# A change to a kernel

A Trainium2 kernel in raw Bass. Each change is traced through the code before it is run; then its result is given, and at the end why.

## The inputs

From the reference program:

~~~python
D_MODEL = 1024
BATCH = 1
SEQ = 256
DEPTH = 2
N_META = 16
D_FF = 2816
NORM_EPS = 1e-6
RET_HEADS = 4
RET_DK = 128
RET_DV = 128
RET_CHUNK = 128
GDN_HEADS = 4
GDN_DK = 128
GDN_DV = 128
GDN_CONV = 4
GDN_CHUNK = 64
GDN_QKV = 2 * GDN_HEADS * GDN_DK + GDN_HEADS * GDN_DV
SWA_HEADS = 8
SWA_KV_HEADS = 2
SWA_DH = 64
SWA_WINDOW = 128
SB_HEADS = 8
SB_DH = 64
ATT_BLOCK = 128
AB_WIDTHS = (RET_HEADS * RET_DK, RET_HEADS * RET_DK, RET_HEADS * RET_DV, RET_HEADS * RET_DV,
             GDN_QKV, GDN_HEADS * GDN_DV, GDN_HEADS, GDN_HEADS)
AB_IN = 2 * RET_HEADS * RET_DK + 2 * RET_HEADS * RET_DV + GDN_QKV + GDN_HEADS * GDN_DV + 2 * GDN_HEADS
AB_OUT = RET_HEADS * RET_DV + GDN_HEADS * GDN_DV
CD_WIDTHS = (SWA_HEADS * SWA_DH, SWA_KV_HEADS * SWA_DH, SWA_KV_HEADS * SWA_DH,
             SB_HEADS * SB_DH, SB_HEADS * SB_DH, SB_HEADS * SB_DH)
CD_IN = SWA_HEADS * SWA_DH + 2 * SWA_KV_HEADS * SWA_DH + 3 * SB_HEADS * SB_DH
_drawn_inputs = setup_inputs
def setup_inputs(seed: int = 0) -> dict:
    key = jax.random.key(seed)
    ks = jax.random.split(key, 16)
    f32 = jnp.float32
    n_even = (DEPTH + 1) // 2
    n_odd = DEPTH // 2
    def dense(k, shape, fan_in):
        return jax.random.normal(k, shape, f32) * fan_in ** -0.5
    x = jax.random.normal(ks[0], (BATCH, SEQ, D_MODEL), f32)
    meta_tokens = jax.random.normal(ks[1], (N_META, D_MODEL), f32)
    norm_gains = 1.0 + 0.01 * jax.random.normal(ks[2], (DEPTH, 6, D_MODEL), f32)
    ffn_w_gate = dense(ks[3], (DEPTH, 2, D_MODEL, D_FF), D_MODEL)
    ffn_w_up = dense(ks[4], (DEPTH, 2, D_MODEL, D_FF), D_MODEL)
    ffn_w_down = dense(ks[5], (DEPTH, 2, D_FF, D_MODEL), D_FF)
    ab_w_in = dense(ks[6], (n_even, D_MODEL, AB_IN), D_MODEL)
    ab_conv_w = dense(ks[7], (n_even, GDN_CONV, GDN_QKV), GDN_CONV)
    ab_a_log = jnp.log(jax.random.uniform(ks[8], (n_even, GDN_HEADS), f32, 1.0, 16.0))
    dt = jnp.exp(jax.random.uniform(ks[9], (n_even, GDN_HEADS), f32, math.log(1e-3), math.log(1e-1)))
    ab_dt_bias = dt + jnp.log(-jnp.expm1(-dt))
    ab_out_norm = 1.0 + 0.01 * jax.random.normal(ks[10], (n_even, GDN_DV), f32)
    ab_w_out = dense(ks[11], (n_even, AB_OUT, D_MODEL), AB_OUT)
    cd_w_in = dense(ks[12], (n_odd, D_MODEL, CD_IN), D_MODEL)
    cd_sinks = jax.random.normal(ks[13], (n_odd, SWA_HEADS), f32)
    cd_w_out = dense(ks[14], (n_odd, CD_OUT, D_MODEL), CD_OUT)
    return {"x": x, "meta_tokens": meta_tokens, "norm_gains": norm_gains,
            "ffn_w_gate": ffn_w_gate, "ffn_w_up": ffn_w_up, "ffn_w_down": ffn_w_down,
            "ab_w_in": ab_w_in, "ab_conv_w": ab_conv_w, "ab_a_log": ab_a_log, "ab_dt_bias": ab_dt_bias,
            "ab_out_norm": ab_out_norm, "ab_w_out": ab_w_out,
            "cd_w_in": cd_w_in, "cd_sinks": cd_sinks, "cd_w_out": cd_w_out}
def setup_inputs(seed=0):
    import zlib
    import numpy as np
    out = dict(_drawn_inputs(seed))
    spreads = {}
    factors = {'ab_out_norm': 8.0, 'cd_sinks': 8.0}
    for name, (base, spread) in spreads.items():
        noise = np.random.default_rng([zlib.crc32(name.encode()), seed]).standard_normal(out[name].shape)
        drawn = base * np.exp(spread * noise) if base else spread * noise
        out[name] = __import__('jax').numpy.asarray(drawn.astype(out[name].dtype))
    for name, factor in factors.items():
        out[name] = (out[name] * factor).astype(out[name].dtype)
    return out
~~~

## The kernel

This version passes the check below. Parts that the changes do not touch are left out, as marked.

~~~python
from contextlib import ExitStack
import concourse.bass as bass
from concourse import mybir
import numpy as np
F32 = mybir.dt.float32
F32R = mybir.dt.float32r
ALU = mybir.AluOpType
ACT = mybir.ActivationFunctionType
AX = mybir.AxisListType
P = 128
N_META = 16
SEQ = 256
T = N_META + SEQ
D = 1024
KD = D // P
# ... lines 16 to 18 left out
CB = 256
# ... lines 20 to 22 left out
NPAIR = FF // CB
NBLK = D // CB
THIRDS = ((0, 8), (8, 15), (15, 22))
NT = len(THIRDS)
NDOWN = NBLK * NT
LAST_ROWS = ((0, 4), (4, 8), (8, 12), (12, 16), (16, 19), (19, 22))
# ... lines 29 to 35 left out
AB_CHUNKS = AB_IN // CB
# ... lines 37 to 40 left out
TAIL = 32
TP = 2 * P + TAIL
N_MASKS = 8
UPPER, UPPER32, LOWER, LOWER32, DIAG16, MERGE = 0, 1, 2, 3, 4, 5
TOK = [(0, P), (P, P), (2 * P, T - 2 * P)]
AB_FIRST = {"rq": 0, "rk": 512, "rv": 1024, "rg": 1536, "gq": 2048, "gk": 2560, "gv": 3072, "gz": 3584}
AB_ROLE = [("gk", 0), ("gk", 1), ("rv", 0), ("rv", 1), ("gq", 0), ("gq", 1), ("gv", 0), ("gv", 1),
           ("rk", 0), ("rk", 1), ("rq", 0), ("rq", 1), ("rg", 0), ("rg", 1), ("gz", 0), ("gz", 1)]
AB_BANK = (0, 2, 4, 0, 2, 0, 2, 0, 2, 0, 2, 0, 2, 0, 0, 0)
AB_CONV = (0, 1, 4, 5, 6, 7)
# ... lines 51 to 55 left out
AB_SPLITS = 3
PAIR_SWAP = [lane ^ 1 for lane in range(32)]
HS, DH = 8, 64
WINDOW = 128
NEG = -1e30
SB_TILES = [(0, 0), (P, P), (T - P, 2 * P)]
SBW = sum(T - q0 for _, q0 in SB_TILES)
CD_ORDER = [3, 5, 4, 6, 2, 0, 1, 7, 8]
CD_BANK = (0, 2, 4, 0, 2, 0, 2, 2, 2)
# ... lines 65 to 97 left out
        self.engine, self.sem, self.n = engine, sem, 0
# ... lines 99 to 102 left out
def build(nc, a, c, out):
# ... lines 104 to 114 left out
    def sem(name):
        return ctx.enter_context(nc.semaphore(name))
    with ctx:
# ... lines 118 to 122 left out
        yT = sb("yT", [KD, T])
        u_hi = sb("u_hi", [KD, T], F32R)
        u_lo = sb("u_lo", [KD, T], F32R)
# ... lines 126 to 128 left out
        ident = sb("ident", [P])
# ... lines 130 to 163 left out
        beta9 = sb("beta9", [9])
# ... lines 165 to 189 left out
        dmat = sb("dmat", [9, P])
# ... lines 191 to 194 left out
        XX = sb("XX", [2, 9, P])
        r_place = place[0]
        R = sb("R", [9, P])
        ba_f = at("ba_f", [P, T], F32, r_place)
        off_diag = at("off_diag", [P, 8, P], F32, r_place)
# ... lines 200 to 209 left out
        w1 = dN
        s_decayed = R[:, 0:HG, :]
        ktail, vnew, S = PP[:, 0, 0:8, :], PP[:, 1, 0:HG, :], PP[:, 1, HG:2 * HG, :]
        O = gv[:, :, :].rearrange("p h t -> p (h t)").rearrange("p (n c) -> p n c", c=P)
        place[0] = scratch
        sbq = sb("sbq", [HS // 2, T])
        sbk = sb("sbk", [HS // 2, T])
# ... lines 217 to 221 left out
        before = sb("before", [SBW])
# ... lines 223 to 234 left out
        ps = ctx.enter_context(nc.psum_tensor("ps", [P, 8, BANK], F32))
# ... lines 236 to 292 left out
        s_evac = sem("ab_chunk_scaled")
# ... lines 294 to 296 left out
        s_csilu = sem("conv_silu_done")
        s_gsilu = sem("ab_gate_silu_done")
        s_rot = sem("rotated")
# ... lines 300 to 306 left out
        s_attn = sem("ret_scores_decayed")
# ... lines 308 to 314 left out
        s_mhi = sem("mixed_hi_ready")
        s_mlo = sem("mixed_lo_ready")
# ... lines 317 to 328 left out
        s_qkd = sem("qk_decayed")
        s_A = sem("A_ready")
        s_AT = sem("A_transposed")
        s_ATc = sem("A_transposed_copied")
# ... lines 333 to 337 left out
        s_iload = sem("block_inverses_loaded")
        s_gdec = sem("qk_inputs_decayed")
        s_vT = sem("v_transposed")
# ... lines 341 to 347 stand in the diff
        s_w2 = sem("merge_products")
        s_T = sem("merge_done")
        s_ks = sem("k_state_ready")
        s_rhs = sem("rhs_ready")
        s_vn = sem("v_new_ready")
        s_vnc = sem("v_new_copied")
# ... lines 354 to 375 left out
        s_woc = sem("window_out_copied")
# ... lines 377 to 387 left out
        UNITS = 4
# ... lines 389 to 396 left out
            n, keys = unit_shape(u)
            return probs[:, u % 2, 0:n * keys].rearrange("p (n c) -> p n c", c=keys)
# ... lines 399 to 404 stand in the diff
            return masks[:, n:n + 1, :].to_broadcast([P, count, P])
        subs, n, f = [], 0, 0
# ... lines 407 to 411 left out
        def rows(n):
            for kind, b, _, _ in subs:
                if b <= n < b + SIZES[kind]:
                    if b + SIZES[kind] == n_chunks and n - b >= 2 * NPAIR:
                        k0, k1 = LAST_ROWS[(n - b - 2 * NPAIR) % len(LAST_ROWS)]
                        return 2 * (k1 - k0)
                    if kind == "ffn" and n - b >= 2 * NPAIR:
                        k0, k1 = THIRDS[(n - b - 2 * NPAIR) % NT]
# ... lines 420 to 432 left out
        def rstd_two(slot, tok=slice(0, T)):
            return rstd[:, slot:slot + 1, tok].to_broadcast([P, 2, tok.stop - tok.start])
        def two(b, tok=slice(0, T)):
# ... lines 436 to 443 left out
        def _(sp):
# ... lines 445 to 451 left out
            for k, (kind, b, layer, f) in enumerate(subs):
# ... lines 453 to 489 left out
                if kind == "ab":
                    w_in = a["ab_w_in"][0].rearrange("(k p) c -> p k c", p=P)
                    w_out = a["ab_w_out"][0].rearrange("(k p) c -> p k c", p=P)
                    for n, (what, m) in enumerate(AB_ROLE):
                        c0 = AB_FIRST[what] + m * CB
# ... lines 495 to 515 left out
                    for i in range(NBLK):
                        c0 = block_at("ab", i) * CB
                        load(b + AB_CHUNKS + i, w_out[:, :, c0:c0 + CB])
                if kind == "cd":
# ... lines 520 to 532 left out
                    for i in range(NBLK):
                        c0 = block_at("cd", i) * CB
# ... lines 535 to 560 left out
        def _(act):
            step = Steps(act, s_act)
            def hi(n):
                if n >= n_chunks:
                    return
                act.wait_ge(s_raw[n % NR], 16 * (n // NR + 1))
                if n >= NW:
                    act.wait_ge(s_used, n - NW + 1)
                act.activation(w_hi[:, n % NW, 0:rows(n) * CB], raw[:, n % NR, 0:rows(n) * CB], ACT.Copy)\
                    .then_inc(s_hi, 1)
# ... lines 571 to 579 left out
            def y_block(k, i, n):
# ... lines 581 to 584 left out
                if last:
                    act.wait_ge(s_ytile, k + 1)
                    act.activation(y_sq[:, q % 2, 0, tok], ps[:, 2 * blk, tok], ACT.Square).then_inc(s_ysq0, 1)
                    act.activation(yT[:, 2 * blk, tok], ps[:, 2 * blk, tok], ACT.Copy,
                                   scale=gain(layer, norm_of(k) + 1, 2 * blk))
# ... lines 590 to 631 left out
            def ab(k, b):
                to = {"gq": gq, "gk": gk, "gv": gv, "rk": rk, "rq": rq, "rg": rg, "gz": gz}
# ... lines 634 to 636 left out
                def tap(q):
                    n = AB_CONV[q]
                    what, half = AB_ROLE[n]
                    act.wait_ge(s_evac, AB_EVAC.index(n) + 1)
                    if q >= 2:
                        act.wait_ge(s_csilu, q - 1)
# ... lines 643 to 646 left out
                def conv_silu(q):
                    act.wait_ge(s_conv, q + 1)
                    act.activation(chunk_of(AB_CONV[q]), cacc[:, q % 2, :, :], ACT.Silu).then_inc(s_csilu, 1)
                def l2_square(x, m, count):
                    act.activation(l2sq[:, m:m + count, :], x[:, m:m + count, 0:T], ACT.Square).then_inc(s_l2sq, 1)
                def l2_root(v):
# ... lines 653 to 656 left out
                    act.activation(l2r[:, :, :], l2r[:, :, :], ACT.Exp, scale=-0.5, bias=LN_QSCALE if v else 0.0)\
                        .then_inc(s_l2r, 1)
                def raw_copy(i):
                    n = AB_ROT[i]
# ... lines 661 to 669 stand in the diff
                def v_new(t):
                    lo_, hi_ = GROUPS[t]
                    act.wait_ge(s_vn, t + 1)
                    act.activation(vnew[:, 0:hi_ - lo_, :], blocks(4, lo_, hi_), ACT.Copy).then_inc(s_vnc, 1)
                def out(t):
                    lo_, hi_ = GROUPS[t]
                    act.wait_ge(s_o, t + 1)
                    act.activation(O[:, lo_:hi_, :], blocks(5, lo_, hi_), ACT.Copy).then_inc(s_oc2, 1)
                    act.wait_ge(s_oc2, t + 1)
                    act.activation(XX[:, 0, lo_:hi_, :], O[:, lo_:hi_, :], ACT.Square).then_inc(s_osq, 1)
                def out_root(t):
# ... lines 681 to 683 left out
                    act.activation(r9[:, lo_:hi_], r9[:, lo_:hi_], ACT.Exp, scale=-0.5).then_inc(s_ort, 1)
                def ret_copy(h0):
                    act.wait_ge(s_pv, h0 // 2 + 1)
                    act.activation(ret[:, h0:h0 + 2, :], ps[:, 2:4, 0:T], ACT.Copy).then_inc(s_ret, 1)
                    act.wait_ge(s_ret, h0 // 2 + 1)
                    act.activation(attn[:, h0:h0 + 2, 0:T], ret[:, h0:h0 + 2, :], ACT.Square).then_inc(s_rsq, 1)
# ... lines 690 to 715 left out
                for lo_, hi_ in GROUPS:
                    act.activation(eG[:, lo_:hi_, :], blocks(4 + lo_ // 4, lo_, hi_), ACT.Exp).then_inc(s_dexp, 1)
                act.activation(dmat[:, :, :], dT[:, :, :], ACT.Exp).then_inc(s_dexp, 1)
                tap(2)
                hi(b + 8)
# ... lines 721 to 727 stand in the diff
                hi(b + 10)
                conv_silu(3)
                act.wait_ge(s_csilu, 4)
                l2_square(gq, 0, 4)
                act.preload_act_table_set(EXP_SET)
                raw_copy(0)
                l2_root(1)
                hi(b + 11)
# ... lines 736 to 744 stand in the diff
                hi(b + 13)
                conv_silu(4)
                tap(5)
# ... lines 748 to 757 stand in the diff
                for t, (_, n) in enumerate(TOK):
                    act.wait_ge(s_rvT, t + 1)
                    act.activation(rv_tok[0:n, t, :], ps[0:n, (2, 3, 7)[t], :], ACT.Copy).then_inc(s_rvc, 1)
# ... lines 761 to 763 left out
                hi(b + AB_CHUNKS + 1)
# ... lines 765 to 770 left out
                act.activation(attn[:, :, 0:T], attn[:, :, 0:T], ACT.Exp, scale=-0.5).then_inc(s_rrt, 1)
                out(1)
                act.wait_ge(s_m32, 1)
                act.activation(mix_hi[:, :, :], yT[:, 0:4, :], ACT.Copy).then_inc(s_mhi, 1)
# ... lines 775 to 786 left out
            def cd(k, b):
# ... lines 788 to 818 left out
                def window_out(u):
                    act.wait_ge(s_wo, u + 1)
                    src = ps[:, 6 + u % 2, :]
                    if u == 0:
                        act.activation(yT[:, 0:4, 0:P], blocks(6, 0, 4), ACT.Copy).then_inc(s_woc, 1)
                    elif u < 3:
                        act.activation(yT[:, 2 * u - 2:2 * u, P:2 * P], blocks(6 + u % 2, 0, 2), ACT.Copy).then_inc(s_woc, 1)
                    else:
                        act.activation(yT[:, 0:4, 2 * P:T], src[:, 0:64].rearrange("p (n c) -> p n c", c=16), ACT.Copy)\
# ... lines 828 to 842 stand in the diff
                window_exps(1)
                hi(b + 10)
                act.wait_ge(s_cvT, 1)
                act.activation(cv_tok[:, 0:2, :], ps[:, 4, 0:2 * P].rearrange("p (t c) -> p t c", c=P), ACT.Copy)
                act.activation(cv_tok[0:16, 2, :], ps[0:16, 4, 2 * P:3 * P], ACT.Copy).then_inc(s_vTc, 1)
                window_transposed(0)
# ... lines 849 to 868 stand in the diff
                out_projection(k, b + CD_CHUNKS)
            def last_down(f, b):
                n = b + 2 * NPAIR
                for i in range(2):
                    hi(n + i + 3)
# ... lines 874 to 932 left out
        def _(dve):
# ... lines 934 to 936 left out
            def lo(n):
                if n >= n_chunks:
                    return
                dve.wait_ge(s_hi, n + 1)
                src, dst = raw[:, n % NR, 0:rows(n) * CB], w_lo[:, n % NR, 0:rows(n) * CB]
                dve.tensor_tensor(dst, src, w_hi[:, n % NW, 0:rows(n) * CB].bitcast(F32), ALU.subtract)\
                    .then_inc(s_lo, 1)
# ... lines 944 to 949 left out
            def product(b, f, j):
# ... lines 951 to 954 left out
                to = prod[:, j % 2, :, tok]
                step.done(dve.tensor_tensor(to, gates[:, j % 2, :, tok], two(pair_banks(j) + 2, tok), ALU.mult))
                dve.tensor_tensor(to, to, rstd_two(1, tok), ALU.mult).then_inc(s_prod, 1)
            def hidden_lo(f, j):
                dve.wait_ge(s_hhi, NPAIR * f + j + 1)
                to, tok = slice(2 * j, 2 * j + 2), ffn_tokens[f]
# ... lines 961 to 982 left out
            def input_lo(k, layer, g):
                for m in (2 * g, 2 * g + 1):
                    dve.wait_ge(s_uhi, KD * k + m + 1)
                    dve.scalar_tensor_tensor(u_lo[:, m, :], hT[:, m, :], gain(layer, norm_of(k), m),
                                             u_hi[:, m, :].bitcast(F32), ALU.mult, ALU.subtract).then_inc(s_ulo, 1)
            def make_input(k, kind, layer):
# ... lines 989 to 992 left out
                for g in range(KD // 2):
                    if k and g + 1 < KD // 2:
                        update_h(k, 2 * g + 2, 2 * g + 4)
                    if k == 0 and g == 2:
                        dve.wait_ge(s_hi, 1)
                        dve.tensor_tensor(w_lo[:, 0, RAW // 2:RAW], raw[:, 0, RAW // 2:RAW],
                                          w_hi[:, 0, RAW // 2:RAW].bitcast(F32), ALU.subtract).then_inc(s_lo, 1)
                    input_lo(k, layer, g)
                if k == 0:
                    lo(1)
                    lo(2)
                for g in range(1, KD // 2):
# ... lines 1005 to 1014 stand in the diff
                    add_squares(k, blk)
            def ab(k, b):
                sm = [small[:, n, :].rearrange("p (t h) -> p t h", h=HG) for n in range(8)]
                to = {"gq": gq, "gk": gk, "gv": gv, "rk": rk, "rq": rq, "rv": rv, "rg": rg, "gz": gz}
                def chunk_of(n):
                    what, m = AB_ROLE[n]
                    return to[what][:, 2 * m:2 * m + 2, 0:T]
                def evac(n):
                    dve.wait_ge(s_used, b + n + 1)
                    dve.tensor_tensor(chunk_of(n), two(AB_BANK[n]), rstd_two(1), ALU.mult).then_inc(s_evac, 1)
                def conv(q):
                    what, half = AB_ROLE[AB_CONV[q]]
# ... lines 1027 to 1037 left out
                def rotate(i):
                    x = chunk_of(AB_ROT[i])
                    cos, sin = (rope[:, z:z + 1, :].to_broadcast([P, 2, T]) for z in range(2))
                    dve.wait_ge(s_rraw, i + 1)
                    step.done(dve.stream_shuffle(rot[:, :, :], x, PAIR_SWAP))
                    dve.tensor_tensor(rot[:, :, :], rot[:, :, :], sin, ALU.mult)
                    step.done(dve.tensor_tensor(x, x, cos, ALU.mult))
                    dve.tensor_tensor(x, x, rot[:, :, :], ALU.add).then_inc(s_rot, 1)
                    dve.wait_ge(s_rot, i + 1)
                def block_inverses():
# ... lines 1048 to 1052 left out
                    for s_ in (2, 4, 8):
                        low, first, second, to = (part(blk_a, s_, 16 * s_), part(blk_i, s_, 0), part(blk_i, s_, 17 * s_),
# ... lines 1055 to 1079 left out
                def start_inverse(g):
                    lo_, hi_ = GROUPS[g]
                    shape = [P, hi_ - lo_, 8, BK]
                    dve.tensor_tensor(XX[:, 0, lo_:hi_, :].rearrange("p q (b c) -> p q b c", c=BK),
# ... lines 1084 to 1103 stand in the diff
                    dve.tensor_tensor(attn[:, h_, 0:T], ps[:, 2:4, 0:T], decay[:, h_, :], ALU.mult)
                    dve.tensor_tensor(attn[:, h_, T:2 * T - P], ps[:, 2:4, T:2 * T - P], decay[:, h_, 0:T - P], ALU.mult)
                    dve.tensor_tensor(attn[0:16, h_, 2 * T - P:2 * T - P + 16], ps[0:16, 2:4, 2 * T - P:2 * T - P + 16],
                                      decay[0:16, h_, 0:16], ALU.mult).then_inc(s_attn, 1)
                def right_side(t):
                    lo_, hi_ = GROUPS[t]
# ... lines 1110 to 1113 left out
                    dve.tensor_tensor(R[:, lo_:hi_, :], R[:, lo_:hi_, :], vtmp, ALU.subtract).then_inc(s_rhs, 1)
                def out_sum(t):
                    lo_, hi_ = GROUPS[t]
                    dve.wait_ge(s_osq, t + 1)
                    dve.tensor_reduce(r9[:, lo_:hi_], XX[:, 0, lo_:hi_, :], AX.X, ALU.add).then_inc(s_oss, 1)
# ... lines 1119 to 1123 left out
                def out_gated(t):
                    c0, n = TOK[t]
# ... lines 1126 to 1208 left out
                lo(b + 11)
                dve.wait_ge(s_qk, 1)
                for lo_, hi_ in GROUPS:
                    ins = dve.tensor_tensor(dT[:, lo_:hi_, :], dT[:, lo_:hi_, :], blocks(4 + lo_ // 4, lo_, hi_), ALU.mult)
                ins.then_inc(s_qkd, 1)
                dve.wait_ge(s_iload, 16)
# ... lines 1215 to 1253 stand in the diff
                dve.tensor_copy(S, blocks(6, 0, 4)).then_inc(s_S, 1)
                right_side(1)
                lo(b + AB_CHUNKS + 1)
                dve.wait_ge(s_S, 1)
                dve.tensor_tensor(s_decayed, S, over(egl[:, :], [P, HG, P]), ALU.mult)
# ... lines 1259 to 1265 left out
                dve.tensor_tensor(yT[:, 0:4, :], rg[:, :, :], attn[:, :, 0:T], ALU.mult).then_inc(s_m32, 1)
                dve.wait_ge(s_o, 2)
                dve.tensor_tensor(S, s_decayed, blocks(6, 0, 4), ALU.add).then_inc(s_S, 1)
                out_sum(1)
                dve.wait_ge(s_m32, 1)
                dve.wait_ge(s_mhi, 1)
                dve.tensor_tensor(mix_lo[:, :, :], yT[:, 0:4, :], mix_hi[:, :, :].bitcast(F32), ALU.subtract).then_inc(s_mlo, 1)
# ... lines 1273 to 1287 left out
            def cd(k, b):
# ... lines 1289 to 1334 left out
                def window_norm(u):
# ... lines 1336 to 1340 left out
                    dve.tensor_tensor(unit_probs(u), unit_probs(u), over(total, [P, n, keys]), ALU.mult).then_inc(s_wp, 1)
                def evac(st):
                    c_ = CD_ORDER[st - 1]
                    dve.wait_ge(s_used, b + st)
                    bank = CD_BANK[st - 1]
                    if c_ == 2:
                        for head in range(2):
                            src = slice(head * DH, (head + 1) * DH)
                            for half in range(2):
                                dve.tensor_tensor(kdup[half * DH:(half + 1) * DH, head, :], ps[src, bank, 0:T],
                                                  rstd[src, 1, :], ALU.mult)
                        ins = dve.tensor_tensor(cv[:, :], ps[:, bank + 1, 0:T], rstd[:, 1, :], ALU.mult)
                    else:
                        to, m = (cq, c_) if c_ < 2 else ((sbq, sbk, sbv)[(c_ - 3) // 2], (c_ - 3) % 2)
                        ins = dve.tensor_tensor(to[:, 2 * m:2 * m + 2, 0:T], two(bank), rstd_two(1), ALU.mult)
                    ins.then_inc(s_cdc, 1)
                dve.wait_ge(s_rstd, 2 * k + 1)
                evac(1)
                evac(2)
                lo(b + 4)
                evac(3)
# ... lines 1362 to 1380 stand in the diff
                evac(8)
                window_max(2)
                window_norm(1)
                lo(b + 9)
                window_norm(2)
                window_max(3)
                evac(9)
                stick_weights(0)
                window_norm(3)
# ... lines 1390 to 1397 stand in the diff
                for z in range(2):
                    cols = slice(z * BANK, (z + 1) * BANK)
                    for i in range(len(LAST_ROWS)):
                        lo(n + len(LAST_ROWS) * z + i + 3)
# ... lines 1402 to 1404 left out
                    for t in range(2):
                        dve.wait_ge(s_yts, 2 * z + t + 1)
                        if z:
                            dve.tensor_tensor(y_root[:, t:t + 1], y_sums[:, t, 0:1], y_sums[:, t, 1:2], ALU.add).then_inc(s_ytot, 1)
                        step.done(dve.tensor_tensor(y_tok[:, t, cols], ps[:, 2 * z + t, :], g_row[:, cols], ALU.mult))
                        if z:
                            dve.wait_ge(s_yroot, t + 1)
                            for x in range(2):
                                c_ = slice(x * BANK, (x + 1) * BANK)
                                dve.scalar_tensor_tensor(y_tok[:, t, c_], y_tok[:, t, c_], y_root[:, t:t + 1], h_tok[:, t, c_],
                                                         ALU.mult, ALU.add).then_inc(s_otok, 1)
# ... lines 1416 to 1469 left out
        def _(pe):
# ... lines 1471 to 1526 left out
            def keep_clock(k):
                bank = {"ffn": 3, "ab": 1, "cd": 3}[subs[k][0]]
# ... lines 1529 to 1564 left out
            def mm(o, lhsT, rhs, start=True, stop=True):
                return pe.matmul(o, lhsT, rhs, start=start, stop=stop, skip_group_check=True)
            def ab(k, b):
                def feat(x, q):
                    return x[:, q % 4, q // 4 * P:(q // 4 + 1) * P]
                def col(bank, q):
                    return ps[:, bank, q % 4 * P:(q % 4 + 1) * P]
# ... lines 1572 to 1575 left out
                def proj(n, m):
                    ins = tile(b + n, m, AB_BANK[n] + m, u_hi, u_lo)
                    if m:
                        ins.then_inc(s_used, 1)
                def l2_sum(v):
                    for m in range(HG):
# ... lines 1582 to 1603 stand in the diff
                        for t, (c0, w) in enumerate(TOK):
                            ins = mm(ps[0:w, 2 + h % 2, off:off + T - c0], rk[:, h, c0:c0 + w], rq[:, h, c0:T])
                            off += T - c0
                    ins.then_inc(s_score, 1)
                def ret_out(h0):
                    for h in (h0, h0 + 1):
# ... lines 1610 to 1619 left out
                def out_and_state(t):
                    if t == 2:
                        tails(5, 0, gq, lambda h: S[:, h, :])
                    for q in range(*GROUPS[t]):
                        if t == 1:
                            mm(col(5, q), feat(gq, q), S[:, q - 4, :], True, False)
                        ins = mm(col(5, q), dT[:, q, :], vnew[:, q % 4, :], t == 0, True)
                    if t < 2:
                        for q in range(*GROUPS[t]):
                            ins = mm(col(6, q), ktail[:, q, :], vnew[:, q % 4, :])
                    ins.then_inc(s_o, 1)
# ... lines 1631 to 1634 left out
                def out_half(i, m, half):
                    n, bank = b + AB_CHUNKS + i, 2 * block_at("ab", i) + m
# ... lines 1637 to 1700 left out
                pe.wait_ge(s_evac, 7)
# ... lines 1702 to 1704 left out
                pe.wait_ge(s_ATc, 3)
                l2_sum(1)
                pe.wait_ge(s_evac, 8)
# ... lines 1708 to 1712 left out
                proj(9, 1)
                pe.wait_ge(s_rraw, 1)
                proj(10, 0)
                pe.wait_ge(s_ktail, 1)
                pe.wait_ge(s_l2, 2)
                for q in range(8):
# ... lines 1719 to 1733 stand in the diff
                pe.wait_ge(s_rraw, 3)
                proj(12, 0)
                merge_first(1)
                proj(12, 1)
                merge_second(1)
# ... lines 1739 to 1770 stand in the diff
                pe.wait_ge(s_gdec, 1)
                for h in range(HG):
                    ins = mm(col(7, h), feat(gk, 4 + h), S[:, h, :])
# ... lines 1774 to 1778 left out
                pe.wait_ge(s_evac, 11)
# ... lines 1780 to 1783 left out
                pe.wait_ge(s_vnc, 2)
# ... lines 1785 to 1809 left out
                pe.wait_ge(s_mlo, 3)
# ... lines 1811 to 1822 left out
            def cd(k, b):
                def half(s):
                    return slice(s * DH, (s + 1) * DH)
                offs = [0, T, 2 * T - P]
                def stick_scores(x):
# ... lines 1828 to 1837 stand in the diff
                    pe.wait_ge(s_aw, 1) if x else pe.wait_ge(s_zc, 2)
                    for h in range(4):
                        for j, i in ((0, 0), (0, 1), (1, 1)):
                            q0, q1 = SB_TILES[j][1], SB_TILES[i][1]
                            mm(ps[:, 4 + h, offs[j] + q1 - q0:offs[j] + T - q0],
# ... lines 1843 to 1898 left out
                def window_out(u):
# ... lines 1900 to 1902 left out
                    bank = 6 + u % 2
# ... lines 1904 to 1950 left out
                window_out(3)
                stick_out(1)
# ... lines 1953 to 1959 stand in the diff
                            ins = half_tile(n + i, 2 * block_at("cd", i), m, half_, out_tokens(k))
                        if half_:
                            ins.then_inc(s_used, 1)
                for i in (2, 3):
                    tiles(n + i, 2 * block_at("cd", i), u_hi, u_lo, final=i == 3, tok=out_tokens(k))
# ... lines 1965 to 1994 left out
            for m in range(KD):
                c0 = (2 + m // 4) * P + m % 4 * N_META
# ... lines 1997 to 2045 left out
~~~

## The check

Each version is built for the chip and then run in the instruction-level simulator with its race detector on. The run must end, and the outputs must be finite and agree with the reference within bounds. A version can fail by a data race, a semaphore race, a deadlock, NaN or inf, wrong values, a read of memory that it has not written, or a refusal by the build. The simulator fills memory that was never written with NaN and refuses most reads of bytes that still belong to an earlier tile.

## Change 1, to the kernel above

~~~diff
--- before.py
+++ after.py
@@ -341,7 +341,8 @@
         s_R = sem("beta_v_ready")
         s_X0 = sem("inverse_started")
         s_XT = sem("inverse_transposed")
-        s_XTc = sem("inverse_transposed_copied")
+        s_X1 = sem("second_merge_copied")
+        s_X2 = sem("last_merge_copied")
         s_E = sem("off_diagonal_ready")
         s_w1 = sem("merge_first_product")
         s_w1c = sem("merge_first_copied")
@@ -399,6 +400,12 @@
         GROUPS = ((0, 4), (4, 8), (8, 9))
         def blocks(bank, lo_, hi_):
             return ps[:, bank, 0:(hi_ - lo_) * P].rearrange("p (n c) -> p n c", c=P)
+        def merge_ps(m, bank):
+            n = (TAIL, 2 * TAIL)[m - 1]
+            return ps[:, bank, 0:8 * n].rearrange("p (q c) -> p q c", c=n)
+        def merge_w1(m):
+            n = (TAIL, 2 * TAIL)[m - 1]
+            return w1[:, :, :].rearrange("p q c -> p (q c)")[:, 0:8 * n].rearrange("p (q c) -> p q c", c=n)
         def over(col, shape):
             return col.unsqueeze(2).to_broadcast(shape)
         def mask(n, count):
@@ -661,9 +668,23 @@
                     act.wait_ge(s_used, b + n + 1)
                     act.activation(chunk_of(n), two(AB_BANK[n]), ACT.Copy).then_inc(s_rraw, 1)
                 def merge_copy(m):
-                    for g, (lo_, hi_) in enumerate(GROUPS[:2]):
-                        act.wait_ge(s_w1, 2 * m + g + 1)
-                        act.activation(w1[:, lo_:hi_, :], blocks(4 + g, lo_, hi_), ACT.Copy).then_inc(s_w1c, 1)
+                    if m == 0:
+                        for g, (lo_, hi_) in enumerate(GROUPS[:2]):
+                            act.wait_ge(s_w1, g + 1)
+                            act.activation(w1[:, lo_:hi_, :], blocks(4 + g, lo_, hi_), ACT.Copy).then_inc(s_w1c, 1)
+                        return
+                    act.wait_ge(s_w1, 2 + m)
+                    for r in ((slice(TAIL, 2 * TAIL), slice(3 * TAIL, P)), (slice(P // 2, P),))[m - 1]:
+                        ins = act.activation(merge_w1(m)[r, :, :], merge_ps(m, 3 + m)[r, :, :], ACT.Copy)
+                    ins.then_inc(s_w1c, 1)
+                def merge_result(m):
+                    act.wait_ge(s_w2, 2 + m)
+                    if m == 1:
+                        for r, c0 in ((slice(TAIL, 2 * TAIL), 0), (slice(3 * TAIL, P), 2 * TAIL)):
+                            ins = act.activation(XX[r, 0, 0:8, c0:c0 + TAIL], merge_ps(1, 6)[r, :, :], ACT.Copy)
+                        ins.then_inc(s_X1, 1)
+                    else:
+                        act.activation(XX[0:P // 2, 1, 0:8, P // 2:P], merge_ps(2, 7)[0:P // 2, :, :], ACT.Copy).then_inc(s_X2, 1)
                 def gate_silu(n):
                     act.wait_ge(s_evac, AB_EVAC.index(n) + 1)
                     act.activation(chunk_of(n), chunk_of(n), ACT.Silu).then_inc(s_gsilu, 1)
@@ -721,7 +742,7 @@
                 act.preload_act_table_set(SILU_SET)
                 act.wait_ge(s_AT, 1)
                 for lo_, hi_ in GROUPS:
-                    act.activation(dmat[:, lo_:hi_, :], blocks(4 + lo_ // 4, lo_, hi_), ACT.Copy).then_inc(s_ATc, 1)
+                    act.activation(dmat[:, lo_:hi_, :], blocks(4 + lo_ // 4, lo_, hi_), ACT.Copy, scale=-1.0).then_inc(s_ATc, 1)
                 hi(b + 9)
                 tap(3)
                 conv_silu(2)
@@ -736,9 +757,6 @@
                 raw_copy(1)
                 act.preload_act_table_set(SILU_SET)
                 hi(b + 12)
-                for g, (lo_, hi_) in enumerate(GROUPS):
-                    act.wait_ge(s_XT, g + 1)
-                    act.activation(XX[:, 1, lo_:hi_, :], blocks(4 + g, lo_, hi_), ACT.Copy).then_inc(s_XTc, 1)
                 tap(4)
                 raw_copy(2)
                 merge_copy(0)
@@ -748,10 +766,12 @@
                 raw_copy(3)
                 hi(b + 14)
                 merge_copy(1)
+                merge_result(1)
                 conv_silu(5)
                 hi(b + 15)
                 merge_copy(2)
                 gate_silu(12)
+                merge_result(2)
                 gate_silu(13)
                 hi(b + AB_CHUNKS)
                 v_new(0)
@@ -828,15 +848,13 @@
                             .then_inc(s_woc, 1)
                 def softplus(x):
                     act.activation(lb[x][:, :, :], lb[x][:, :, :], ACT.Ln, bias=1.0).then_inc(s_sp, 1)
-                hi(b + 4)
-                hi(b + 5)
+                for n in range(4, 8):
+                    hi(b + n)
                 stick_scores(0)
                 softplus(0)
-                hi(b + 6)
+                hi(b + 8)
                 stick_scores(1)
                 softplus(1)
-                hi(b + 7)
-                hi(b + 8)
                 hi(b + 9)
                 stick_exp(0)
                 window_exps(0)
@@ -849,20 +867,22 @@
                 stick_exp(1)
                 window_out(0)
                 window_exps(2)
-                hi(b + 11)
                 window_transposed(1)
                 window_out(1)
                 window_exps(3)
+                hi(b + 11)
                 window_transposed(2)
                 for t in range(3):
                     act.wait_ge(s_cvT, t + 2)
                     act.activation(sbv_tok[:, t, :], ps[:, (2, 3, 0)[t], :], ACT.Copy).then_inc(s_vTc, 1)
                 window_out(2)
                 window_transposed(3)
+                act.wait_ge(s_woc, UNITS - 1)
+                act.activation(u_hi[:, 0:4, 0:2 * P], yT[:, 0:4, 0:2 * P], ACT.Copy).then_inc(s_mhi, 1)
                 stick_out(0)
                 window_out(3)
                 act.wait_ge(s_woc, UNITS)
-                act.activation(u_hi[:, 0:4, :], yT[:, 0:4, :], ACT.Copy).then_inc(s_mhi, 1)
+                act.activation(u_hi[:, 0:4, 2 * P:T], yT[:, 0:4, 2 * P:T], ACT.Copy).then_inc(s_mhi, 1)
                 stick_out(1)
                 act.wait_ge(s_soc, 2)
                 act.activation(u_hi[:, 4:8, :], yT[:, 4:8, :], ACT.Copy).then_inc(s_mhi, 1)
@@ -1005,10 +1025,10 @@
                     dve.wait_ge(s_hsq, KD // 2 * k + g + 1)
                     step.done(dve.tensor_tensor(h_sq[:, 0, :, :], h_sq[:, 0, :, :], h_sq[:, g, :, :], ALU.add))
                 dve.tensor_tensor(h_sq[:, 0, 0, :], h_sq[:, 0, 0, :], h_sq[:, 0, 1, :], ALU.add).then_inc(s_hadd, 1)
-            def split_lo(half):
-                dve.wait_ge(s_mhi, AB_SPLITS + half + 1)
+            def split_lo(n, half, tok):
+                dve.wait_ge(s_mhi, AB_SPLITS + n + 1)
                 m = slice(4 * half, 4 * half + 4)
-                dve.tensor_tensor(u_lo[:, m, :], yT[:, m, :], u_hi[:, m, :].bitcast(F32), ALU.subtract).then_inc(s_mlo, 1)
+                dve.tensor_tensor(u_lo[:, m, tok], yT[:, m, tok], u_hi[:, m, tok].bitcast(F32), ALU.subtract).then_inc(s_mlo, 1)
             def out_projection(k, b):
                 for blk in range(NBLK):
                     lo(b + blk + 3)
@@ -1084,20 +1104,25 @@
                                       blk_x[:, lo_:hi_, :].unsqueeze(2).to_broadcast(shape),
                                       masks[:, DIAG16, :].rearrange("p (b c) -> p b c", c=BK).unsqueeze(1).to_broadcast(shape),
                                       ALU.mult).then_inc(s_X0, 1)
-                def off_diagonal(m):
+                def off_diagonal():
+                    for lo_, hi_ in GROUPS[:2]:
+                        dve.tensor_tensor(off_diag[:, lo_:hi_, :], dmat[:, lo_:hi_, :], mask(MERGE, 4), ALU.mult)\
+                            .then_inc(s_E, 1)
+                def transposed(lo_, hi_):
+                    dve.transpose(XX[:, 1, lo_:hi_, :], XX[:, 0, lo_:hi_, :]).then_inc(s_XT, 1)
+                def first_merged():
                     for g, (lo_, hi_) in enumerate(GROUPS[:2]):
-                        if m:
-                            dve.wait_ge(s_w1, 2 * (m - 1) + g + 1)
-                        dve.tensor_tensor(off_diag[:, lo_:hi_, :], dmat[:, lo_:hi_, :], mask(MERGE + m, 4), ALU.mult)\
-                            .then_inc(s_E, 1)
-                def merged(m):
+                        dve.wait_ge(s_w2, g + 1)
+                        dve.tensor_tensor(XX[:, 0, lo_:hi_, :], XX[:, 0, lo_:hi_, :], blocks(6 + g, lo_, hi_), ALU.add)\
+                            .then_inc(s_T, 1)
                     for g, (lo_, hi_) in enumerate(GROUPS[:2]):
-                        dve.wait_ge(s_w2, 2 * m + g + 1)
-                        if m < 2:
-                            dve.tensor_tensor(XX[:, 0, lo_:hi_, :], XX[:, 0, lo_:hi_, :], blocks(6 - 2 * g, lo_, hi_),
-                                              ALU.subtract)
-                        dve.tensor_tensor(XX[:, 1, lo_:hi_, :], XX[:, 1, lo_:hi_, :],
-                                          blocks(7 - 2 * g if m < 2 else 6 + g, lo_, hi_), ALU.subtract).then_inc(s_T, 1)
+                        dve.wait_ge(s_T, g + 1)
+                        transposed(lo_, hi_)
+                def second_merged():
+                    dve.wait_ge(s_w2, 3)
+                    for r, to in ((TAIL, 0), (3 * TAIL, 2 * TAIL)):
+                        ins = dve.transpose(XX[to:to + TAIL, 1, 0:8, r:r + TAIL], merge_ps(1, 6)[r:r + TAIL, :, :])
+                    ins.then_inc(s_XT, 1)
                 def decayed(h0):
                     h_ = slice(h0, h0 + 2)
                     dve.wait_ge(s_score, h0 // 2 + 1)
@@ -1215,39 +1240,38 @@
                 for g in range(3):
                     start_inverse(g)
                 dve.wait_ge(s_ATc, 3)
-                off_diagonal(0)
+                off_diagonal()
+                dve.wait_ge(s_X0, 3)
+                transposed(0, 9)
                 rotate(0)
+                lo(b + 12)
                 rotate(1)
-                lo(b + 12)
+                first_merged()
                 conv(4)
-                merged(0)
-                off_diagonal(1)
+                lo(b + 13)
                 rotate(2)
-                lo(b + 13)
                 conv(5)
-                merged(1)
-                off_diagonal(2)
-                rotate(3)
+                second_merged()
                 evac(12)
                 lo(b + 14)
+                rotate(3)
                 dve.wait_ge(s_vT, 1)
                 dve.tensor_tensor(R[:, 8:9, :], ps[:, 6, 0:P].unsqueeze(1), over(beta9[:, 8:9], [P, 1, P]), ALU.mult)\
                     .then_inc(s_R, 1)
+                evac(13)
+                dve.wait_ge(s_csilu, 6)
+                dve.wait_ge(s_vT, 2)
+                for g, (lo_, hi_) in enumerate(GROUPS[:2]):
+                    dve.tensor_tensor(R[:, lo_:hi_, :], blocks(4 + g, lo_, hi_), over(beta9[:, lo_:hi_], [P, 4, P]),
+                                      ALU.mult).then_inc(s_R, 1)
+                decayed(0)
+                lo(b + 15)
+                decayed(2)
                 for t in (gk, gq):
                     dve.tensor_tensor(t[:, :, P:2 * P], t[:, :, P:2 * P], eG[:, 4:8, :], ALU.mult)
                     ins = dve.tensor_tensor(t[:, :, 2 * P:TP], t[:, :, 2 * P:TP],
                                             eG[:, 8, :].rearrange("p (h t) -> p h t", t=TAIL), ALU.mult)
                 ins.then_inc(s_gdec, 1)
-                evac(13)
-                dve.wait_ge(s_csilu, 6)
-                decayed(0)
-                merged(2)
-                lo(b + 15)
-                dve.wait_ge(s_vT, 2)
-                for g, (lo_, hi_) in enumerate(GROUPS[:2]):
-                    dve.tensor_tensor(R[:, lo_:hi_, :], blocks(4 + g, lo_, hi_), over(beta9[:, lo_:hi_], [P, 4, P]),
-                                      ALU.mult).then_inc(s_R, 1)
-                decayed(2)
                 evac(14)
                 lo(b + AB_CHUNKS)
                 dve.wait_ge(s_o, 1)
@@ -1362,19 +1386,19 @@
                 lo(b + 5)
                 evac(4)
                 lo(b + 6)
+                lo(b + 7)
                 evac(5)
                 stick_log_beta(0)
                 stick_log_rest(0)
+                lo(b + 8)
                 evac(6)
                 stick_log_beta(1)
                 stick_log_rest(1)
-                lo(b + 7)
                 evac(7)
                 stick_exponents(0)
                 step.done(dve.tensor_copy(sinks8[:, 0, :].rearrange("p (s a) -> p s a", s=2),
                                           sinks8[:, 1, :].rearrange("p (a s) -> p s a", s=2)))
                 window_max(0)
-                lo(b + 8)
                 window_max(1)
                 stick_exponents(1)
                 window_norm(0)
@@ -1390,8 +1414,9 @@
                 lo(b + 10)
                 stick_weights(1)
                 lo(b + 11)
-                split_lo(0)
-                split_lo(1)
+                split_lo(0, 0, slice(0, 2 * P))
+                split_lo(1, 0, slice(2 * P, T))
+                split_lo(2, 1, slice(0, T))
                 out_projection(k, b + CD_CHUNKS)
             def last_down(f, b):
                 n = b + 2 * NPAIR
@@ -1582,22 +1607,40 @@
                         ins = mm(ps[:, 4 + m, 0:T], ones[:, :], l2sq[:, m, :])
                     ins.then_inc(s_l2sum, 1)
                 def merge_first(m):
-                    for g, (lo_, hi_) in enumerate(GROUPS[:2]):
-                        pe.wait_ge(s_E, 2 * m + g + 1)
-                        pe.wait_ge(s_T, 2 * m) if m else pe.wait_ge(s_X0, g + 1)
-                        for q in range(lo_, hi_):
-                            ins = mm(col(4 + g, q), off_diag[:, q, :], XX[:, 0, q, :])
-                        ins.then_inc(s_w1, 1)
+                    if m == 0:
+                        for g, (lo_, hi_) in enumerate(GROUPS[:2]):
+                            pe.wait_ge(s_E, g + 1)
+                            pe.wait_ge(s_X0, g + 1)
+                            for q in range(lo_, hi_):
+                                ins = mm(col(4 + g, q), off_diag[:, q, :], XX[:, 0, q, :])
+                            ins.then_inc(s_w1, 1)
+                        return
+                    n = (TAIL, 2 * TAIL)[m - 1]
+                    pe.wait_ge(s_T, 2) if m == 1 else pe.wait_ge(s_X1, 1)
+                    for q in range(8):
+                        for r in range(0, P, 2 * n):
+                            ins = mm(merge_ps(m, 3 + m)[r + n:r + 2 * n, q, :], dmat[r:r + n, q, r + n:r + 2 * n],
+                                     XX[r:r + n, 0, q, r:r + n])
+                    ins.then_inc(s_w1, 1)
                 def merge_second(m):
-                    for g, (lo_, hi_) in enumerate(GROUPS[:2]):
-                        pe.wait_ge(s_w1c, 2 * m + (g + 1 if m < 2 else 2))
-                        for q in range(lo_, hi_):
-                            if m < 2:
-                                mm(col(6 - 2 * g, q), XX[:, 1, q, :], w1[:, q, :])
-                                ins = mm(col(7 - 2 * g, q), w1[:, q, :], XX[:, 1, q, :])
-                            else:
-                                ins = mm(col(6 + g, q), w1[:, q, :], XX[:, 1, q, :])
-                        ins.then_inc(s_w2, 1)
+                    if m == 0:
+                        pe.wait_ge(s_XT, 1)
+                        for g, (lo_, hi_) in enumerate(GROUPS[:2]):
+                            pe.wait_ge(s_w1c, g + 1)
+                            for q in range(lo_, hi_):
+                                ins = mm(col(6 + g, q), XX[:, 1, q, :], w1[:, q, :])
+                            ins.then_inc(s_w2, 1)
+                        return
+                    pe.wait_ge(s_w1c, 2 + m)
+                    pe.wait_ge(s_XT, 3 if m == 1 else 4)
+                    for q in range(8):
+                        if m == 1:
+                            for r in (TAIL, 3 * TAIL):
+                                ins = mm(merge_ps(1, 6)[r:r + TAIL, q, :], XX[r:r + TAIL, 1, q, r:r + TAIL],
+                                         merge_w1(1)[r:r + TAIL, q, :])
+                        else:
+                            ins = mm(merge_ps(2, 7)[0:P // 2, q, :], merge_w1(2)[P // 2:P, q, :], XX[P // 2:P, 1, q, P // 2:P])
+                    ins.then_inc(s_w2, 1)
                 def scores(h0):
                     for h in (h0, h0 + 1):
                         off = 0
@@ -1719,15 +1762,9 @@
                     mm(col(4 + q // 4, q), feat(gk, q), feat(gq, q))
                 tails(6, 0, gk, lambda h: gq[:, :, 2 * P:TP]).then_inc(s_qk, 1)
                 proj(10, 1)
-                pe.wait_ge(s_qkd, 1)
-                for g, (lo_, hi_) in enumerate(GROUPS):
-                    pe.wait_ge(s_X0, g + 1)
-                    for q in range(lo_, hi_):
-                        ins = pe.transpose(col(4 + g, q), XX[:, 0, q, :], ident[:, :])
-                    ins.then_inc(s_XT, 1)
                 pe.wait_ge(s_rraw, 2)
                 proj(11, 0)
-                pe.wait_ge(s_XTc, 3)
+                pe.wait_ge(s_qkd, 1)
                 merge_first(0)
                 proj(11, 1)
                 merge_second(0)
@@ -1739,32 +1776,33 @@
                 pe.wait_ge(s_rraw, 4)
                 proj(13, 0)
                 merge_first(2)
+                proj(13, 1)
                 pe.wait_ge(s_csilu, 6)
+                pe.wait_ge(s_XT, 4)
                 tails(6, 0, gv, lambda h: ident[:, :]).then_inc(s_vT, 1)
-                proj(13, 1)
-                pe.wait_ge(s_rot, 4)
-                pe.wait_ge(s_evac, 9)
-                scores(0)
-                pe.wait_ge(s_R, 1)
                 merge_second(2)
                 for q in range(8):
                     ins = pe.transpose(col(4 + q // 4, q), feat(gv, q), ident[:, :])
                 ins.then_inc(s_vT, 1)
-                pe.wait_ge(s_attn, 1)
-                scores(2)
+                pe.wait_ge(s_rot, 3)
+                pe.wait_ge(s_evac, 9)
+                scores(0)
                 pe.wait_ge(s_evac, 10)
                 proj(14, 0)
                 pe.wait_ge(s_R, 3)
-                pe.wait_ge(s_T, 6)
+                pe.wait_ge(s_X2, 1)
                 v_new(0)
+                pe.wait_ge(s_attn, 1)
+                pe.wait_ge(s_rot, 4)
+                scores(2)
+                proj(14, 1)
+                pe.wait_ge(s_vnc, 1)
+                out_and_state(0)
                 pe.wait_ge(s_attn, 2)
                 for t, (c0, w) in enumerate(TOK):
                     for h in range(HR):
                         ins = mm(ps[0:w, (2, 3, 7)[t], h * P:(h + 1) * P], rv[:, h, c0:c0 + w], center[:, :])
                     ins.then_inc(s_rvT, 1)
-                proj(14, 1)
-                pe.wait_ge(s_vnc, 1)
-                out_and_state(0)
                 pe.wait_ge(s_rvc, 3)
                 ret_out(0)
                 pe.wait_ge(s_S, 1)
@@ -1828,10 +1866,11 @@
                     pe.wait_ge(s_cdc, x + 3)
                     if x:
                         pe.wait_ge(s_zc, x)
-                    for h in range(4 * x, 4 * x + 4):
+                    for h0 in (4 * x, 4 * x + 2):
                         for j, (k0, q0) in enumerate(SB_TILES):
-                            ins = mm(ps[:, 4 + h % 4, offs[j]:offs[j] + T - q0], sbk[half(h % 2), h // 2, k0:k0 + P],
-                                     sbq[half(h % 2), h // 2, q0:T])
+                            for h in (h0, h0 + 1):
+                                ins = mm(ps[:, 4 + h % 4, offs[j]:offs[j] + T - q0], sbk[half(h % 2), h // 2, k0:k0 + P],
+                                         sbq[half(h % 2), h // 2, q0:T])
                     ins.then_inc(s_z, 1)
                 def stick_sums(x):
                     pe.wait_ge(s_lm, x + 1)
@@ -1953,7 +1992,7 @@
                 n = b + CD_CHUNKS
                 pe.wait_ge(s_wtc, UNITS)
                 for half_ in range(2):
-                    pe.wait_ge(s_mlo, AB_SPLITS + half_ + 1)
+                    pe.wait_ge(s_mlo, AB_SPLITS + half_ + 2)
                     for i in range(2):
                         pe.wait_ge(s_lo, n + i + 1)
                         for m in range(2):
~~~

### Trace

1. The diff, hunk by hunk:
   - s_XTc is replaced by s_X1 and s_X2.
   - merge_ps and merge_w1 are packed views: merge 1 is 8×32 = 256 columns, merge 2 is 8×64 = 512 columns.
   - ACT merge_copy is rewritten for m=1,2, and merge_result is added on banks 6 and 7.
   - dmat is copied with scale -1.0.
   - ACT's copy of the PE transposes is removed.
   - The cd `hi` calls move, and the u_hi split becomes three pieces.
   - DVE split_lo takes (n, half, tok).
   - off_diagonal is used for merge 0 only; transposed, first_merged and second_merged are new.
   - DVE's ab order and cd `lo` order change.
   - PE merge_first and merge_second are rewritten, the XX transposes are removed, and the scores, v_new and rvT order moves.
   - PE stick_scores is interleaved, and the s_mlo wait becomes +2.

2. Algebra. Is the sign still right? dmat is now minus the transposed A. Merge 0 adds its product where the old code subtracted. Merge 1 forms `dmat[r:r+n, q, r+n:r+2n]`ᵀ·X11 = -A21·X11 on rows 32–63 and 96–127. merge_second(1) multiplies by lhsT XX[...,1] = X22ᵀ, giving X21. Merge 2 computes w1ᵀ·X22ᵀ = X21ᵀ into XX[0:64,1,:,64:128]. The signs agree.

3. Is a 32×32-block transpose enough for XX[:,1]? At start the 16-blocks lie inside diagonal 32-blocks, and after merge 0 the 32-blocks are the whole matrix, so transposing within each block gives the full transpose, zeros included. second_merged puts X21ᵀ at [0:32, 32:64] and [64:96, 96:128] explicitly. transposed(0,9) covers chunk 8. Every byte of XX[:,1] that is read has a writer.

4. Counts.
   - s_XT: 1 from transposed(0,9), 2 and 3 from first_merged, 4 from second_merged. PE waits 1, 3, 4.
   - s_w1: 2, 3, 4; ACT waits 1, 2, then 2+m = 3, 4.
   - s_w1c: 2, 3, 4; PE waits 1, 2, 3, 4.
   - s_w2: 2, 3, 4; DVE waits 1, 2, 3 and ACT waits 3, 4.
   - s_T reaches 2, and the printed waits ask for no more than 2.
   
   All are met.

5. PE operands. Base partitions 0, 32, 64 and 96 with K=32, or 0 and 64 with K=64, are legal positions. In merge_first(1), row tiles 0 and 64 write quadrants 1 and 3 of bank 4. In merge_second(1), row tiles 32 and 96 write quadrants 1 and 3 of bank 6. The Trainium skill (PSUM) measures the row-tile collision within one bank × quadrant, and these quadrants differ. Each matmul is its own group with start=True, so a cleared bit loses no partial sum.

6. Bank reuse.
   - merge_first(0) overwrites the qk banks 4 and 5 after s_qkd.
   - merge_first(1) takes bank 4 after s_w1c ≥ 2, seen in merge_second(0).
   - merge_second(1) takes bank 6 after s_T 2.
   - merge_first(2) takes bank 5, whose reader was counted in s_w1c 2.
   - `tails(6, 0, gv…)` overwrites bank 6: DVE's read is closed by `pe.wait_ge(s_XT, 4)`, ACT's by s_X1 in merge_first(2).
   - The gv transposes use banks 4 and 5 after s_w1c 4.
   - rvT uses bank 7 after s_X2, and out_and_state(0) uses 5 and 6 after s_R 3.

7. SBUF reuse. w1 is rewritten by merge_copy(1) after s_w1 3, which PE raises behind merge_second(0); matmuls complete in order. merge_copy(2) likewise waits for s_w1 4, behind merge_second(1). off_diag shares R's place, but only merge_first(0) reads it now, and DVE has waited for s_w2 before writing R. ACT's write of XX[32:64,0,…] follows s_w2 3, which follows PE's wait for s_XT 3, so DVE's transposing read of XX[:,0] is over.

8. Do ACT and DVE meet on bank 6? `act.wait_ge(s_w2, 2 + m)` with m=1 and `dve.wait_ge(s_w2, 3)` release on the same increment. Both then read merge_ps(1, 6) on rows 32–63 and 96–127. No printed wait orders them: ACT's tap(5) precedes merge_copy(1), and conv_silu(5) comes after merge_result(1). The Trainium skill (PSUM) counts reads against reads in one bank × quadrant as a collision on the chip. Both accesses are reads and neither changes data, so an ordinary conflicting-access detector finds no write here. Whether this check also models read-read collisions is not shown. This stays open as the main risk.

9. Deadlock in ab, DVE against ACT and PE. first_merged needs merge_second(0), which needs ACT merge_copy(0) behind raw_copy(2), which needs proj(10,1); none needs a later DVE step. conv(5) needs tap(5), behind conv_silu(4), behind conv(4), which DVE has issued. second_merged needs proj(12,1), fed by lo(b+12). csilu 6 follows merge_result(1), which needs only s_w2 3. decayed(0) needs scores(0), whose waits s_rot 3 and s_evac 9 come from earlier DVE work. decayed(2) needs scores(2), behind s_R 3, s_X2, s_attn 1 and s_rot 4, all earlier on DVE or ACT. gdec comes after these, and PE waits for it only later. No cycle appears.

10. Does scores(0) with s_rot 3 have its inputs? The bank waits make the first three raw copies chunks 8, 9 and 10: rk halves 0 and 1, and rq half 0. Heads 0 and 1 need 8 and 10. scores(2) waits for s_rot 4. Bank 2/3 reuse is closed by s_evac 9 (chunk 12) and s_attn 1.

11. cd split. s_mhi goes to 4, 5, 6; split_lo waits AB_SPLITS + n + 1 = 4, 5, 6. s_mlo goes to 4, 5, 6, and PE waits 5 before half 0 and 6 before half 1. The early u_hi write covers tokens 0–255 after s_woc 3, and units 0, 1, 2 fill exactly those columns. PE's projection reads of u_hi have ended, since the sbv_tok copies ahead on ACT need the last sbv chunks evacuated.

12. cd `hi` and `lo`. hi(b+4..7) now precede stick_scores(0), and lo(b+7) precedes evac(5). NW, NR and PE's projection order are left out, so the exact slack cannot be formed. lo(b+8) follows stick_log_rest(0), while hi(b+8) follows softplus(0), consistent with the new order. The interleaved stick_scores heads go to different banks and keep the same final increment.

13. Weighing. Values, counts and write hazards close on the printed lines. The riskiest new access is the double read of bank 6; its reuse by PE is closed by `pe.wait_ge(s_XT, 4)` and s_X1, but the two readers are mutually unordered. If that read pair is rejected, the failure is a bank conflict; the unseen weight-slot depth is a smaller risk. The likelier forecast is a pass, since no unordered pair includes a write.

Verdict before the run: it passes the check (chance of passing: 61 in 100).

### Result

The version failed with a data race.

~~~text
PsumBankConflict: PSUM bank conflict (core 0): DVE READ(ps) and the earlier Activation READ(ps) both use PSUM bank 6, partitions 32-63, and nothing orders them: the earlier instruction is Activation instruction #173 and engine DVE is only synchronized with Activation instructions through #172.
Prior Instruction I-914 : ACT Activation wait:S[merge_products]>=3 out=[dt.float32@XX_112_set+73728:[[2304, 32], [128, 8], [1, 32]]] in=[dt.float32@ps_set+134144:[[4096, 32], [1, 256]], 0, 1, 0] func=ActivationFunctionType.Copy 
Current Instruction I-2338 : DVE StreamTranspose wait:S[merge_products]>=3 out=[dt.float32@XX_112_set+1184:[[2304, 32], [128, 8], [1, 32]]] in=[dt.float32@ps_set+134144:[[4096, 32], [1, 256]]] 
~~~

## Trying a fix

Step 8 found it: Activation #173 (I-914) and DVE's StreamTranspose (I-2338) both read bank 6, partitions 32-63, released alike by merge_products ≥ 3, while DVE is synchronized only through #172. `second_merged` must also wait for `s_X1`, raised after ACT's reads.

~~~diff
--- before.py
+++ after.py
@@ -1121,4 +1121,5 @@
                 def second_merged():
                     dve.wait_ge(s_w2, 3)
+                    dve.wait_ge(s_X1, 1)
                     for r, to in ((TAIL, 0), (3 * TAIL, 2 * TAIL)):
                         ins = dve.transpose(XX[to:to + TAIL, 1, 0:8, r:r + TAIL], merge_ps(1, 6)[r:r + TAIL, :, :])
~~~

`s_X1` rises on ACT's second copy out of bank 6, so both DVE transposes follow both ACT reads. No cycle arises: `merge_result(1)` waits only for `s_w2` 3, and the ACT work before it already had to finish for that count. No semaphore total changes. `merge_result(2)` reads bank 7 with no DVE reader beside it. What remains is a second fault hidden behind this one, perhaps in the reordered cd part. Chance of passing: 82 in 100.

The patched version read memory that it had not written, or went out of bounds.

~~~text
RuntimeError: Attempt to read data for sbuf tensor rope_95 (id: 52) accessed memory that's potentially conflicting with
  - rg_98 (line 107, 
~~~

### A second try, on top of the first

The first fault is gone: no conflict on bank 6 is reported, and the run now meets another that it hid. The message, cut after "line 107,", says that a read of rope_95 touched bytes that may belong to rg_98. `rotate` reads `rope` for cos and sin. `evac(12)` writes `rg`, since `AB_ROLE[12]` is ("rg", 0). The kernel ran `rotate(3)`, then `evac(12)`; the change runs `evac(12)`, `lo(b + 14)`, `rotate(3)`. The places of `rope` and `rg` are left out, but the message implies that they overlap, so the last rotation likely reads cos and sin after `evac(12)` has claimed their bytes. No wait can cure this, as both run on DVE in program order. A repair can restore the order of the last `rope` read before the first `rg` write. `evac(13)` already comes later.

~~~diff
--- before.py
+++ after.py
@@ -1254,7 +1254,7 @@
                 conv(5)
                 second_merged()
+                rotate(3)
                 evac(12)
                 lo(b + 14)
-                rotate(3)
                 dve.wait_ge(s_vT, 1)
                 dve.tensor_tensor(R[:, 8:9, :], ps[:, 6, 0:P].unsqueeze(1), over(beta9[:, 8:9], [P, 1, P]), ALU.mult)\
~~~

All four rotations now read `rope` before `rg` is written. `rotate(3)` waits for `s_rraw` 4, raised by `raw_copy(3)`, which ACT runs before `merge_copy(1)`; `second_merged` already depended on that, so no cycle is added. Counts stay. The remaining risk is another shared place: `decayed` now writes `attn` before the last reads of `eG`, and those places are left out, as is the depth of the cd weight slots. Chance of passing: 72 in 100.

The patched version passed the check.

The pass confirms both patches together; the patched version was not run on a chip. The second patch was run only on top of the first. `s_X1` supplies the missing order and makes the kept `dve.wait_ge(s_w2, 3)` redundant. The second patch takes back the later place that the change gave `rotate(3)`. The second fault lay in `ab`, not in the cd part that the first try named as a possible place. The second try inferred the shared place of `rope` and `rg` from its message, since those lines are left out. The remaining risks that it named did not fail the check.

## Why change 1 failed

The deciding rule is in the Trainium skill's PSUM page: two engines may not use one bank × quadrant at once, reads against reads included. Before the change the merge products in banks 6 and 7 had one reader, DVE in `merged`, and ACT's `merge_copy` read banks 4 and 5.

The rule of the second fault is that, where two tensors share bytes, the last read of the values that one holds must come before the other's first write there. Before the change, program order on DVE gave that: all four calls of `rotate` preceded `evac(12)`. Waits and counts cannot show such a slip, because it is a matter of the order of calls on one engine.

On a chip (not run) an overlap of the two bank 6 reads would do harm. The page measures ScalarE-read with VectorE-read on one bank × quadrant raising `PSUM_COLLISION`, with mostly wrong data. Whether a given run overlaps depends on timing.

The trace in hindsight. Step 8 found the exact pair and the missing order, and cited the rule that decides it. It then discounted the finding with "an ordinary conflicting-access detector finds no write here", although the cited rule includes reads against reads. Step 13 leaned on the same argument in "no unordered pair includes a write", which is beside the point where reads count too, and ranked a certain lack of order as a mere risk.

Step 6's bank 6 line covered only reuse by later writers and did not compare the two readers. The counts in step 4 recount correctly.

The trace missed the second fault. Step 1 noted that DVE's ab order changes, and step 10 followed the rotations by their counts, but step 7 did not ask what `rotate(3)` reads after `evac(12)` has written `rg`. The shared place is in left-out lines, so the printed code showed only the swapped order, which was worth naming as a risk.

To carry over. When a change gives one PSUM product a second reader on another engine, check that a semaphore orders the two reads in each bank × quadrant. A shared wait on the producer does not order them, and a read-read pair counts as a conflict. When a change moves a step past a write on the same engine, check also whether the bytes that the step reads share a place with the tensor written.
